# A change to a kernel

A Trainium2 kernel in raw Bass. Each change is traced through the code before it is run; then its result is given, and at the end why.

## The inputs

From the reference program:

~~~python
D_MODEL = 2048
BATCH = 1
SEQ = 256
DEPTH = 2
HEAD_DIM = 128
ROPE_THETA = 10000.0
NORM_EPS = 1e-6
A_HEADS = 8
A_WIDTH = A_HEADS * HEAD_DIM
DIL_CONFIGS = ((128, 1), (512, 4), (2048, 16))
B_HEADS = 4
B_VDIM = 2 * HEAD_DIM
B_WIDTH = B_HEADS * B_VDIM
Q_BLOCK = 128
C_HEADS = D_MODEL // HEAD_DIM
C_WIDTH = C_HEADS * HEAD_DIM
MOBA_BLOCK = 256
MOBA_TOPK = 3
MOBA_Q_CHUNK = 16
AB_IN = 3 * A_WIDTH + 3 * B_WIDTH + (A_WIDTH + B_WIDTH)
C_IN = 4 * C_WIDTH
N_AB = (DEPTH + 1) // 2
N_C = DEPTH // 2
DEPTH_2 = 1
GRID_W = 64
CTX_LEN = 256
EPS = 1e-6
D_SGU = D_MODEL // 4
SGU_HEADS = 4
SGU_HD = D_SGU // SGU_HEADS
SGU_CHUNK = 128
D_MLSTM = D_MODEL // 2
MLSTM_HEADS = 4
MLSTM_HD = D_MLSTM // MLSTM_HEADS
MLSTM_CHUNK = 128
QK_CONV = 3
D_POOL = D_MODEL // 4
POOL_WINDOWS = (2, 4, 8, 16)
POOL_GC = D_POOL // len(POOL_WINDOWS)
N_GATES = 2 * 2 * MLSTM_HEADS
OFF_U = 0
OFF_V = OFF_U + D_SGU
OFF_P = OFF_V + D_SGU
OFF_Q = OFF_P + D_POOL
OFF_O = OFF_Q + D_MLSTM
def setup_inputs(seed=0):
    out = dict(first_inputs(seed))
    for name, value in second_inputs(seed + 1).items():
        if name != "x":
            out[name + "_2"] = value
    return out
def setup_inputs(seed=0):
    import zlib
    import numpy as np
    out = dict(_drawn_inputs(seed))
    spreads = {}
    factors = {'norm_ab': 3.896,
     'subln_ab': 7.206,
     'norm_c': 8.0,
     'final_norm': 2.671,
     'ctx_2': 4.337,
     'c_ctx_2': 4.682,
     'ada_b_2': 2.958,
     'norm_mix_2': 4.111,
     'norm_ffn_2': 19.4,
     'sgu_norm_2': 8.0,
     'sgu_b_2': 4.645,
     'mlstm_norm_2': 41.325,
     'pool_scale_2': 3.379,
     'qk_conv_2': 3.021}
    for name, (base, spread) in spreads.items():
        noise = np.random.default_rng([zlib.crc32(name.encode()), seed]).standard_normal(out[name].shape)
        drawn = base * np.exp(spread * noise) if base else spread * noise
        out[name] = __import__('jax').numpy.asarray(drawn.astype(out[name].dtype))
    for name, factor in factors.items():
        out[name] = (out[name] * factor).astype(out[name].dtype)
    return out
~~~

## The kernel

This version passes the check below. Parts that the changes do not touch are left out, as marked.

~~~python
import math
from contextlib import ExitStack
import numpy as np
import concourse.bass as bass
from concourse import mybir
F32, F32R, BF16 = mybir.dt.float32, mybir.dt.float32r, mybir.dt.bfloat16
I32, U32 = mybir.dt.int32, mybir.dt.uint32
ALU, ACT, AX = mybir.AluOpType, mybir.ActivationFunctionType, mybir.AxisListType
P = 128
S = 256
T = S // P
D = 2048
K = D // P
# ... lines 14 to 21 left out
PRE = 4
# ... lines 23 to 61 left out
def kernel_body(nc, A, out):
    ctx = ExitStack()
    with ctx:
# ... lines 65 to 68 left out
        RAW_AT = XT_AT + 32768
        WS_AT = RAW_AT + 32768
# ... lines 71 to 90 left out
        ada_ring = at("ada_ring", [P, 2, D], RAW_AT + 16384)
# ... lines 92 to 111 left out
        c_col = const("c_col", [P, 2, K])
# ... lines 113 to 127 left out
        xc_hi, xc_lo = (at(n, [P, K, S], H_AT + 16384 + i * 32768, F32R) for i, n in enumerate(("xc_hi", "xc_lo")))
# ... lines 129 to 146 left out
        acc = [at(f"acc{i}", [P, D], WS_AT + 16384 + i * 8192) for i in range(2)] + [at(f"acc{i + 2}", [P, D], m_row1_at - 8192 + i * 8192) for i in range(2)]
        q_t = at("q_t", [P, 8, S], XT_AT)
        k_t = at("k_t", [P, 8, S], XT_AT + 8192)
        rows_of = [{n: at(f"row_c_{n}", [MH, 2, S], RAW_AT + 16384 + i * 2048) for i, n in enumerate(("i", "f", "b", "m", "a_true", "nm_true", "wk", "wp"))}]
        rows_of[0]["th"] = at("row_c_th", [MH, 2, S], rot_at)
        rows = {n: at(f"row_{n}", [MH, 2, S], XT_AT + 16384 + i * 2048) for i, n in enumerate(("i", "f", "b", "m", "a_true", "nm_true", "wk", "wp"))}
# ... lines 153 to 214 left out
        v_raw = [at(f"v_raw{i}", [P, D], o) for i, o in enumerate((WS_AT + 16384, WS_AT + 24576, first_const, first_const + 8192))]
# ... lines 216 to 231 left out
        ada_landed = [sem(f"ada_landed{i}") for i in range(2)]
        ada_used = sem("ada_used")
# ... lines 234 to 239 left out
        names = """silu_done acc_summed row_taken gates_multiplied ml_a ml_row ml_exp conv_turned convolved conv_silu conv_scaled
# ... lines 241 to 243 left out
            rings_free half_spread halves_read placed one_hot weights_taken values_free indices_copied values_high values_split values_multiplied vw_high vw_low gelued wg_ready idx_ready mix_squared mix_varied mix_rooted z_weighed y_turned y_high y_low row_summed rows_cleared bias_row_landed row_multiplied x_scaled mod_ready gates_added decays_spread coefs_taken k_turned cols_taken"""
        (silu_done, acc_summed, row_taken, gates_multiplied, ml_a, ml_row, ml_exp, conv_turned, convolved, conv_silu, conv_scaled,
# ... lines 246 to 248 left out
         rings_free, half_spread, halves_read, placed, one_hot, weights_taken, values_free, indices_copied, values_high, values_split, values_multiplied, vw_high, vw_low, gelued, wg_ready, idx_ready, mix_squared, mix_varied, mix_rooted, z_weighed, y_turned, y_high, y_low, row_summed, rows_cleared, bias_row_landed, row_multiplied, x_scaled, mod_ready, gates_added, decays_spread, coefs_taken, k_turned, cols_taken) = (sem(n) for n in names.split())
# ... lines 250 to 261 left out
            plan[name] = dict(n=n, c0=chunks, t0=tiles, **{"from": first})
            chunks += n * Q
            tiles += n + n % 2
        weights.update(ctx=A["w_in_2"][0], lat=A["w_in_2"][0], mix_out=A["w_out_2"][0], wq=A["peer_wq_2"][0])
        plan["ctx"]["to"] = K_AT
# ... lines 267 to 283 left out
                tile(n, lambda n: bass.ds(n * N + g.get("from", 0), N))
# ... lines 285 to 292 left out
        def take_h(act, g, n, s):
            act.wait_ge(chunk_multiplied, PRE + g["c0"] * KC + K * (n + 1))
            act.sem_inc(passed, 1)
            for t in range(T):
                last = act.activation(h[:, t, bass.ds(n * N + g.get("to", 0), N)], bank[:, 2 * s + t, :], ACT.Copy)
# ... lines 298 to 402 left out
                        k = g % GQ * 4 + j
                        act.activation(xf[:, g % 2, j * P:(j + 1) * P], bank[:, g % 3, j * P:(j + 1) * P], ACT.Identity,
                                       scale=scale[:, k:k + 1], bias=0.0 if shift is None else shift[:, k:k + 1])
                    act.drain()
                    act.wait_ge(part_scaled, s0 + g + 1)
                    src = xf[:, g % 2, :].rearrange("p (k n) -> p k n", k=4)
                act.activation(group(xt_hi, g), src, ACT.Copy).then_inc(hi_written, 1)
        def turn_dve(dve, v, scaled):
            def low(g):
                src = xf[:, g % 2, :].rearrange("p (k n) -> p k n", k=4) if scaled else turned(g)
                dve.wait_ge(hi_written, PRE + NG * v + g + 1)
                dve.tensor_tensor(group(xt_lo, g), src, group(xt_hi, g).bitcast(F32), ALU.subtract).then_inc(lo_written, 1)
            for g in range(NG):
                if scaled:
                    (scale, shift), s0 = scaled
                    f = xf[:, g % 2, 2 * P:].rearrange("p (k n) -> p k n", k=2)
                    c = slice(g % GQ * 4 + 2, g % GQ * 4 + 4)
                    dve.drain()
                    dve.wait_ge(blocks_turned, PRE + NG * v + g + 1)
                    last = dve.tensor_tensor(f, bank[:, 4 + g % 3, 0:2 * P].rearrange("p (k n) -> p k n", k=2), wide(scale[:, c].unsqueeze(2), [P, 2, P]), ALU.mult)
                    if shift is not None:
                        dve.drain()
                        last = dve.tensor_tensor(f, f, wide(shift[:, c].unsqueeze(2), [P, 2, P]), ALU.add)
                    last.then_inc(part_scaled, 1)
                    if g:
                        low(g - 1)
                else:
                    low(g)
            if scaled:
                low(NG - 1)
        def split_hi_act(act, g, s):
            q = s // KC
            if s % KC == 0:
                act.wait_ge(w_landed[q % RAW], 16 * (g["c0"] // RAW + q // RAW + 1))
            act.wait_ge(chunk_multiplied, PRE + g["c0"] * KC + s - WS + 1)
            act.activation(w_hi[:, s % WS, :], raw[:, q % RAW, s % KC, :], ACT.Copy).then_inc(hi_ready, 1)
        def split_lo_dve(dve, g, s):
            dve.wait_ge(hi_ready, PRE + g["c0"] * KC + s + 1)
            dve.tensor_tensor(w_lo[:, s % WS, :], raw[:, s // KC % RAW, s % KC, :],
                              w_hi[:, s % WS, :].bitcast(F32), ALU.subtract).then_inc(raw_used, 1)
        def multiply_pe(pe, g, s, n, kk, stationary):
            pe.wait_ge(raw_used, RAW * KC + g["c0"] * KC + s + 1)
            for t in range(T):
                o = bank[:, 2 * (n % 2) + t, :]
                a_hi, a_lo = stationary(kk, t)
                b_hi, b_lo = w_hi[:, s % WS, :], w_lo[:, s % WS, :]
                pe.matmul(o, a_hi, b_hi, start=kk == 0, stop=False, skip_group_check=True)
                pe.matmul(o, a_hi, b_lo, start=False, stop=False, skip_group_check=True)
                last = pe.matmul(o, a_lo, b_hi, start=False, stop=kk == K - 1, skip_group_check=True)
            last.then_inc(chunk_multiplied, 1)
        def xt_block(kk, t):
            return xt_hi[:, kk, t * P:(t + 1) * P], xt_lo[:, kk, t * P:(t + 1) * P]
        def ada_pool(pool):
            w = A["ada_w_2"][0].rearrange("(k p) n -> k p n", p=P)
# ... lines 457 to 480 stand in the diff
            o = acc[to][:, :]
            done = dve.scalar_tensor_tensor(o, ada_ring[:, i % 2, :], c_col[:, v, k:k + 1], o, ALU.mult, ALU.add)
            if last:
                done.then_inc(ada_used, 1)
        GROUPS = {
            "ab": [dict(kind="dilated", q=0, k=1024, v=2048, z=6144), dict(kind="dilated", q=512, k=1536, v=2560, z=6656),
                   dict(kind="difference", q=3072, k=4096, v=5120, z=7168), dict(kind="difference", q=3584, k=4608, v=5632, z=7680)],
            "c": [dict(kind="causal", q=512 * i, k=2048 + 512 * i, v=4096 + 512 * i, z=6144 + 512 * i) for i in range(4)],
        }
        LAYER = {n: dict(name=n, groups=GROUPS[n], into=plan[n + "_in"], out=plan[n + "_out"], p0=8 * i) for i, n in enumerate(("ab", "c"))}
        COLUMNS = ("z", "q", "k", "v")
        NEGATIVE = {"dilated": dil_neg, "difference": cau_neg, "causal": cau_neg}
        SCALE = HD ** -0.5
        W = (P, S)
        OFF = (0, P)
        LAM_INIT = 0.8 - 0.6 * math.exp(-0.3 * 0)
        LEAD = 5
        def pair(L, p):
            g = L["groups"][p // 2]
            return dict(kind=g["kind"], n=L["p0"] + p, tile=L["into"]["t0"] + 4 * (p // 2),
                        **{c: g[c] + 256 * (p % 2) for c in COLUMNS})
        def begins(L, p):
            return 64 * (p // 2) + 53 + (p % 2) * (16 if L["groups"][p // 2]["kind"] == "difference" else 14)
        def turns_y(L, p):
            return begins(L, p) + (20 if L["groups"][p // 2]["kind"] == "difference" else 16)
        def out_slot(s):
            if s < 28:
                return s // 14, s % 14
            if s < 32:
                return (s - 28) // 2, 14 + s % 2
            return s // 16, s % 16
        def layer_sp(sp, L):
            g = L["into"]
            w = weights[g["name"]].rearrange("(q k p) n -> q p k n", k=KC, p=P)
            for n in range(16):
                at_ = L["groups"][n // 4][COLUMNS[n % 4]]
                for q in range(Q):
                    c = g["c0"] + Q * n + q
                    sp.wait_ge(raw_used, KC * (c + 1))
                    sp.dma_start(raw[:, q % RAW, :, :], w[q][:, :, at_:at_ + N]).then_inc(w_landed[q % RAW], 16)
            g = L["out"]
            w = weights[g["name"]].rearrange("(q k p) n -> q p k n", k=KC, p=P)
            for i in range(4 * Q):
                n, kk = out_slot(KC * i)
                sp.wait_ge(raw_used, KC * (g["c0"] + i + 1))
                sp.dma_start(raw[:, i % RAW, :, :], w[kk // KC][:, :, n * N:(n + 1) * N]).then_inc(w_landed[i % RAW], 16)
        def layer_act(act, L):
            g = L["into"]
            for s in range(256):
                n, kk = s // K, s % K
                if n and kk == WS:
                    take_tile_act(act, L, n - 1)
                pairs_act(act, L, s)
                if L["name"] == "ab" and s == 14:
# ... lines 535 to 545 left out
            at_ = L["groups"][n // 4][COLUMNS[n % 4]]
            act.wait_ge(chunk_multiplied, PRE + g["c0"] * KC + K * (n + 1))
            for t in range(T):
                last = act.activation(h[:, t, at_:at_ + N], bank[:, 2 * (n % 2) + t, :], ACT.Silu if n % 4 == 0 else ACT.Copy)
            last.then_inc(evacuated, 1)
        def layer_pe(pe, L):
            g = L["into"]
            for s in range(256):
                n, kk = s // K, s % K
                if kk == 0:
                    pe.wait_ge(evacuated, PRE + g["t0"] + n - 1)
                pairs_pe(pe, L, s)
                if L["name"] == "ab" and s == 8:
                    lam_pe(pe)
                multiply_pe(pe, g, s, n, kk, xt_block)
            g = L["out"]
            def y_block(kk, t):
                pr = pair(L, kk // 2)
                o = kk % 2 * P
                return h_r[:, t, pr["q"] + o:pr["q"] + o + P], h_r[:, t, pr["k"] + o:pr["k"] + o + P]
            for s in range(64):
                n, kk = out_slot(s)
                if kk == 0:
                    pe.wait_ge(evacuated, PRE + g["t0"] + n - 1)
                pairs_pe(pe, L, 256 + s)
                if L["name"] == "ab" and s in (38, 42):
                    sum_cols_pe(pe, (s - 38) // 4, (s - 38) // 4, 0)
                if L["name"] == "c" and s in (10, 22):
                    pe.wait_ge(shifted, PRE + L["p0"] + 8)
                    sum_cols_pe(pe, (s - 10) // 12, (s - 10) // 12, 1)
                if L["name"] == "c":
                    ctx_norm_pe(pe, s)
                if n == 0 and kk % 2 == 0:
                    pe.wait_ge(y_low, L["p0"] + kk // 2 + 1)
                multiply_pe(pe, g, s, n, kk, y_block)
        def layer_dve(dve, L):
            g = L["into"]
            ab = L["name"] == "ab"
            for i in range(2):
                dve.memset(acc[i][:, :], 0.0)
            for s in range(256):
                pairs_dve(dve, L, s)
                split_lo_dve(dve, g, s)
                i = s // 64
                if ab and s == 18:
                    lam_dve(dve)
                if ab and s % 64 in ADA_SLOTS:
                    j = 8 * i + ADA_SLOTS.index(s % 64)
                    modulate(dve, j // 2, j % 2, j // 2, j % 2, j % 2 == 1)
                if not ab and s % 64 in ADA_SLOTS_C:
                    j = ADA_SLOTS_C.index(s % 64)
                    if j % 5 == 4:
                        modulate(dve, 24 + 6 * i + 2 + j // 5 * 3, 0, 8 + 2 * i + j // 5, 2)
                    else:
# ... lines 600 to 607 stand in the diff
                if s in (34, 36, 52):
                    take_residual(dve, g, (34, 36, 52).index(s))
                if ab and s == 46:
                    for v in range(2):
                        sum_cols_dve(dve, v, 0)
# ... lines 613 to 620 stand in the diff
                            last = dve.scalar_tensor_tensor(mod[:, i, :], m_col[:, v * 6 + 1, :], 1.0, g_mix[:, :], ALU.add, ALU.mult)
# ... lines 622 to 639 stand in the diff
            for t in range(T):
                o = x[:, t, n * N:(n + 1) * N]
                last = dve.tensor_tensor(o, bank[:, 2 * (n % 2) + t, :], o, ALU.add)
            last.then_inc(evacuated, 1)
        def pairs_pe(pe, L, s):
            for p in range(8):
                b = begins(L, p)
                if s == b:
                    turn_qk_pe(pe, L, p)
                if s == b + 3:
                    score_pe(pe, L, p)
                if s == b + 10:
                    turn_p_pe(pe, L, p)
                if s == b + 13:
                    mix_pe(pe, L, p)
                if s == turns_y(L, p):
                    turn_y_pe(pe, L, p)
        def pairs_act(act, L, s):
            for p in range(8):
                b = begins(L, p) + LEAD
                if s == b:
                    copy_qk_act(act, L, p)
                if s == b + 5:
                    exp_act(act, L, p)
                if s == b + 10:
                    copy_p_act(act, L, p)
                if s == b + 13 and L["groups"][p // 2]["kind"] == "difference":
                    square_act(act, L, p)
                if s == b + 15 and L["groups"][p // 2]["kind"] == "difference":
                    root_act(act, p)
                if s == turns_y(L, p) + LEAD:
                    y_high_act(act, L, p)
        def pairs_dve(dve, L, s):
            for p in range(8):
                b = begins(L, p) + LEAD
                r = s - 64 * (p // 2) - 4 * (p % 2)
                if r == 38:
                    rope_dve(dve, L, p, "q")
                if r == 54:
                    rope_dve(dve, L, p, "k")
                if s == b + 3:
                    shift_dve(dve, L, p)
                if s == b + 7:
                    weigh_dve(dve, L, p)
                if s == b + 14 and L["groups"][p // 2]["kind"] == "difference":
                    vary_dve(dve, p)
                if s == turns_y(L, p) + LEAD - 3:
                    out_dve(dve, L, p)
                if s == turns_y(L, p) + LEAD + 1:
                    y_low_dve(dve, L, p)
        def rope_dve(dve, L, p, c):
            pr = pair(L, p)
            src = h[:, :, pr[c]:pr[c] + 256].rearrange("p t (h d) -> p t h d", h=2)
            r = rot[:, :, :].rearrange("p t (h d) -> p t h d", h=2)
# ... lines 694 to 696 left out
            dve.wait_ge(evacuated, PRE + pr["tile"] + COLUMNS.index(c) + 1)
# ... lines 698 to 703 left out
        def turn_qk_pe(pe, L, p):
# ... lines 705 to 709 left out
            for i, c in enumerate("qk"):
# ... lines 711 to 813 left out
        def weigh_z_pool(pool, i):
            if LAYER["ab"]["groups"][i]["kind"] == "difference":
                pr = pair(LAYER["ab"], 2 * i)
# ... lines 817 to 823 left out
                newton(dve, stat[:, 26:28], stat[:, 24:26], stat[:, 22:24], stat[:, 28:30])
                dve.drain()
                dve.tensor_scalar(stat[:, 30:32], stat[:, 26:28], 1.0 - LAM_INIT, None, ALU.mult)
                dve.drain()
                dve.wait_ge(z_weighed, p // 2 - 1)
                for t in range(T):
                    z = h[:, t, pr["z"]:pr["z"] + 256]
                    last = dve.scalar_tensor_tensor(z, bank[:, 6, t * 256:(t + 1) * 256], stat[:, 30 + t:31 + t], z, ALU.mult, ALU.mult)
            else:
                dve.wait_ge(mixed, PRE + pr["n"] + 1)
                for t in range(T):
                    for hh in range(2):
                        z = h[:, t, pr["z"] + hh * HD:pr["z"] + (hh + 1) * HD]
                        last = dve.scalar_tensor_tensor(z, bank[:, 6, t * 256 + hh * HD:t * 256 + (hh + 1) * HD],
                                                        stat[:, 12 + 2 * t + hh:13 + 2 * t + hh], z, ALU.mult, ALU.mult)
            last.then_inc(mix_taken, 1)
        def turn_y_pe(pe, L, p):
            pr = pair(L, p)
            pe.wait_ge(mix_taken, PRE + pr["n"] + 1)
            if p % 2 == 0:
                pe.wait_ge(qk_copied, PRE + pr["n"] + 2)
            for t in range(T):
                for j in range(2):
                    last = pe.transpose(bank[:, 4, (2 * t + j) * P:(2 * t + j + 1) * P], h[:, t, pr["z"] + j * P:pr["z"] + (j + 1) * P], eye[:, :])
            last.then_inc(y_turned, 1)
        def y_high_act(act, L, p):
            pr = pair(L, p)
            act.wait_ge(y_turned, pr["n"] + 1)
            act.activation(h_r[:, :, pr["q"]:pr["q"] + 256], bank[:, 4, :].rearrange("p (t n) -> p t n", t=T), ACT.Copy).then_inc(y_high, 1)
        def y_low_dve(dve, L, p):
            pr = pair(L, p)
            dve.wait_ge(y_high, pr["n"] + 1)
            dve.tensor_tensor(h_r[:, :, pr["k"]:pr["k"] + 256], bank[:, 4, :].rearrange("p (t n) -> p t n", t=T),
                              h_r[:, :, pr["q"]:pr["q"] + 256].bitcast(F32), ALU.subtract).then_inc(y_low, 1)
        def lam_pe(pe):
            pe.wait_ge(aux_ready, 1)
            pe.matmul(bank[:, 7, 0:2], ones[:, :], lam[:, 0:2], start=True, stop=True).then_inc(aux_summed, 1)
        def lam_act(act):
            act.wait_ge(aux_summed, 1)
            act.activation(lam[:, 0:2], bank[:, 7, 0:2], ACT.Exp).then_inc(aux_summed, 1)
        def lam_dve(dve):
            dve.wait_ge(aux_summed, 2)
            dve.tensor_tensor(lam[:, 3:4], lam[:, 1:2], lam[:, 0:1], ALU.subtract)
            dve.drain()
            dve.tensor_scalar(lam[:, 2:3], lam[:, 3:4], -LAM_INIT, None, ALU.add)
        def sum_cols_pe(pe, i, v, g):
            pe.wait_ge(ada_used, PRE + {0: 16, 1: 48, 3: 64, 4: 80}[g])
            for kk in range(K):
                o = (v * 6 + g) * K + kk
                last = pe.matmul(bank[:, 7 - v, o:o + 1], acc[i][:, kk * P:(kk + 1) * P], ones[:, 0:1], start=True, stop=True)
            last.then_inc(acc_summed, 1)
        def sum_cols_dve(dve, v, g):
            dve.wait_ge(acc_summed, {(0, 0): 1, (1, 0): 2, (0, 1): 3, (1, 1): 4, (0, 3): 5, (0, 4): 6}[v, g])
            o = (v * 6 + g) * K
# ... lines 878 to 884 stand in the diff
        def take_row_act(act, i):
            act.wait_ge(row_multiplied, i + 1)
            act.activation(m_row[i][:, :].rearrange("p (c n) -> p c n", c=4), bank[:, 4:8, :], ACT.Copy).then_inc(row_taken, 1)
        LAT_TILES = (O_AT, O_AT + N, K_AT, K_AT + N, VM_AT, VM_AT + N, Q_AT, Q_AT + N, U_AT, V_AT, PL_AT)
        CTX_K, CTX_VM = 0, 1024
        def block_turn_pe(pe, v, g, src):
            if g >= 4:
                pe.wait_ge(hi_written, PRE + NG * v + g - 3)
            for j in range(4):
                kk = (g % GQ) * 4 + j
                last = pe.transpose(bank[:, 4 + g % 4, j * P:(j + 1) * P], src[:, g // GQ, kk * P:(kk + 1) * P], eye[:, :])
            last.then_inc(blocks_turned, 1)
        def block_high_act(act, v, g, scale, shift, high):
            act.wait_ge(blocks_turned, PRE + NG * v + g + 1)
            if g >= 2:
                act.wait_ge(lo_written, PRE + NG * v + g - 1)
            for j in range(4):
                k = g % GQ * 4 + j
                act.activation(xg[:, g % 2, j * P:(j + 1) * P], bank[:, 4 + g % 4, j * P:(j + 1) * P], ACT.Identity,
                               scale=scale[:, k:k + 1], bias=shift[:, k:k + 1])
            act.drain()
            act.activation(group(high, g), xg[:, g % 2, :].rearrange("p (k n) -> p k n", k=4), ACT.Copy).then_inc(hi_written, 1)
        def block_low_dve(dve, v, g, high, low):
            dve.wait_ge(hi_written, PRE + NG * v + g + 1)
            dve.tensor_tensor(group(low, g), xg[:, g % 2, :].rearrange("p (k n) -> p k n", k=4),
                              group(high, g).bitcast(F32), ALU.subtract).then_inc(lo_written, 1)
        def square_first_act(act, src, spare):
            act.activation(spare[:, 0, :], src[:, 0, :], ACT.Square, accum_out=small[:, 0:1]).then_inc(act_step, 1)
        def square_second_dve(dve, u, src, spare):
            dve.tensor_tensor_reduce(spare[:, 1, :], src[:, 1, :], src[:, 1, :], 1.0, 0.0, ALU.mult, ALU.add, small[:, 1:2])
            dve.drain()
            dve.wait_ge(act_step, PRE + 2 * u + 1)
            dve.tensor_scalar(small[:, 2:2 + T], small[:, 0:T], 1.0 / D, EPS, ALU.mult, ALU.add).then_inc(norm_step, 1)
        def root_both_act(act, u):
            act.wait_ge(norm_step, PRE + 3 * u + 1)
            act.activation(small[:, 4:4 + T], small[:, 2:2 + T], ACT.Sqrt).then_inc(act_step, 1)
        def root_both_dve(dve, u):
            dve.wait_ge(act_step, PRE + 2 * u + 2)
            newton(dve, small[:, 6:6 + T], small[:, 4:4 + T], small[:, 2:2 + T], small[:, 62:62 + T])
            dve.drain().then_inc(norm_step, 2)
        def normalise_one_act(act, u, t, src, to):
            act.wait_ge(norm_step, PRE + 3 * u + 3)
            act.activation(to[:, t, :], src[:, t, :], ACT.Copy, scale=small[:, 6 + t:7 + t]).then_inc(second_ready, 1)
        def ctx_norm_act(act, s):
            if s == 5:
                act.dma_start(ctx_raw[:, :, :], A["ctx_2"][0].rearrange("(t p) d -> p t d", p=P)).then_inc(ctx_landed, 16)
            if s == 16:
                act.wait_ge(ctx_landed, 16)
                square_first_act(act, ctx_raw, ctx_xn)
            if s == 23:
                root_both_act(act, 2)
            if s == 28:
                act.dma_start(row_w[:, :], A["final_norm"].partition_broadcast(P)).then_inc(aux_landed, 16)
                for dst, src in ((flip, "flip"), (order_neg, "order_neg"), (conv_w, "qk_conv_2"), (sgu_b, "sgu_b_2")):
# ... lines 939 to 976 left out
        def ctx_gemm_act(act):
            g = plan["ctx"]
            for s in range(4 * K):
# ... lines 980 to 982 left out
                if s == 2:
                    act.wait_ge(evacuated, PRE + g["t0"])
                    act.wait_ge(ada_used, PRE + 56)
# ... lines 986 to 1007 left out
        def ctx_gemm_dve(dve):
            g = plan["ctx"]
            for s in range(4 * K):
                split_lo_dve(dve, g, s)
                if s == 3:
                    dve.wait_ge(ada_used, PRE + 56)
# ... lines 1014 to 1036 left out
        def lat_gemm_sp(sp):
            g = plan["lat"]
            w = weights["lat"].rearrange("(q k p) n -> q p k n", k=KC, p=P)
            for n, at_ in enumerate(LAT_TILES):
# ... lines 1041 to 1065 left out
                    ctx_update_pe(pe, (s - 67) // 2)
                multiply_pe(pe, g, s, n, kk, xt_block)
        def lat_gemm_act(act):
            g = plan["lat"]
            for s in range(11 * K):
                n, kk = s // K, s % K
                if kk == WS:
                    if n == 0:
                        take_ctx_act(act, 3)
                    else:
                        take_lat_act(act, n - 1)
                if s == 15:
                    ml_rows_act(act, 0, 0)
                if s == 19:
                    ml_rows_act(act, 0, 1)
                if s == 34:
                    ml_rows_act(act, 0, 2)
                if s >= 43 and s % 2 == 1 and s <= 57:
                    ctx_conv_silu_act(act, (s - 43) // 2)
                if s >= 39 and s % 2 == 1 and s <= 53:
                    ctx_conv_act(act, (s - 39) // 2)
                if 61 <= s < 65:
                    ctx_cols_act(act, s - 61)
                if s >= 69 and s % 2 == 1 and s <= 99:
                    ctx_weigh_act(act, (s - 69) // 2)
                if s == 104:
                    act.wait_ge(rows_cleared, 2)
                    act.dma_start(acc[3][0:1, :], A["ada_b_rows"][:, 1, :]).then_inc(bias_row_landed, 16)
                split_hi_act(act, g, s)
            take_lat_act(act, 10)
            act.sem_inc(evacuated, 1)
        def take_lat_act(act, n):
            if n == 6:
                act.wait_ge(upd_multiplied, 16)
            act.wait_ge(chunk_multiplied, PRE + plan["lat"]["c0"] * KC + K * (n + 1))
            for t in range(T):
                last = act.activation(h[:, t, LAT_TILES[n]:LAT_TILES[n] + N], bank[:, 2 * (n % 2) + t, :], ACT.Copy)
            last.then_inc(evacuated, 1)
        def lat_gemm_dve(dve):
            g = plan["lat"]
            scans = ml_rows_dve(dve, 0)
            for s in range(11 * K):
                split_lo_dve(dve, g, s)
                if s == 8:
                    gates_dve(dve, 0)
                if s in (12, 17) or 22 <= s < 30 or s == 37:
                    next(scans, None)
                if s == 44:
                    dve.memset(h[:, 0, 5632:5632 + 8 * (MD + 1)], 0.0)
                if s == 50:
                    dve.memset(h[:, 1, 5632:5632 + 8 * (MD + 1)], 0.0)
                if s >= 41 and s % 2 == 1 and s <= 55:
                    ctx_conv_dve(dve, (s - 41) // 2)
                if s == 67:
# ... lines 1120 to 1136 stand in the diff
            for kk in range(K):
                a_hi, a_lo = ctx_block(kk, t)
                o = bank[:, 4 + t, 0:32]
                pe.matmul(o, a_hi, wg_parts[:, kk, :], start=kk == 0, stop=False, skip_group_check=True)
                last = pe.matmul(o[:, 0:16], a_lo, wg_parts[:, kk, 0:16], start=False, stop=kk == K - 1, skip_group_check=True)
            if t:
                last.then_inc(gates_multiplied, 1)
        def ctx_conv_pe(pe, i):
            if i == 0:
                pe.wait_ge(evacuated, PRE + plan["lat"]["t0"])
                pe.wait_ge(ml_row, 1)
            if i >= 4:
                pe.wait_ge(convolved, i - 3)
            for t in range(T):
                last = pe.transpose(bank[:, 4 + i % 4, t * P:(t + 1) * P], h[:, t, CTX_K + i * P:CTX_K + (i + 1) * P], eye[:, :])
            last.then_inc(conv_turned, 1)
        def ctx_conv_act(act, i):
            if i == 0:
                act.wait_ge(ctx_landed, 80)
            act.drain()
            act.wait_ge(conv_turned, i + 1)
            act.activation(conv_c[i % 2][:, :], bank[:, 4 + i % 4, 0:S], ACT.Copy, scale=conv_w[:, 8 + i, 1:2]).then_inc(conv_scaled, 1)
        def ctx_conv_dve(dve, i):
            src, dst = bank[:, 4 + i % 4, 0:S], conv_c[i % 2]
            dve.wait_ge(conv_scaled, i + 1)
            dve.scalar_tensor_tensor(dst[:, 1:S], src[:, 0:S - 1], conv_w[:, 8 + i, 0:1], dst[:, 1:S], ALU.mult, ALU.add)
            dve.drain()
            dve.scalar_tensor_tensor(dst[:, 0:S - 1], src[:, 1:S], conv_w[:, 8 + i, 2:3], dst[:, 0:S - 1], ALU.mult, ALU.add).then_inc(convolved, 1)
        def ctx_conv_silu_act(act, i):
            act.wait_ge(convolved, i + 1)
            act.activation(k_tc[:, i, :], conv_c[i % 2][:, :], ACT.Silu).then_inc(conv_silu, 1)
        def ctx_cols_pe(pe, g):
            t, half = g // 2, g % 2
            pe.wait_ge(conv_silu, 8)
            for j in range(4):
                last = pe.transpose(bank[:, 4 + g, j * P:(j + 1) * P], k_tc[:, half * 4 + j, t * P:(t + 1) * P], eye[:, :])
            last.then_inc(k_turned, 1)
        def ctx_cols_act(act, g):
            t, half = g // 2, g % 2
            act.wait_ge(k_turned, g + 1)
            act.activation(h[:, t, CTX_K + half * N:CTX_K + (half + 1) * N], bank[:, 4 + g, :], ACT.Copy, scale=MD ** -0.5).then_inc(cols_taken, 1)
        def ctx_coefs_pe(pe):
            pe.wait_ge(ml_exp, 3)
            pe.wait_ge(decays_spread, 1)
            pe.wait_ge(cols_taken, 1)
            for d in range(2):
                for t in range(T):
                    o = d * 8 + t * 4
                    pe.matmul(bank[:, 4, o:o + 4], rows_of[0]["wk"][:, d, t * P:(t + 1) * P], eye[0:MH, 0:MH], start=True, stop=True)
            pe.matmul(bank[:, 4, 48:64], ones[0:MH, :], decay_x[:, :, :].rearrange("h c n -> h (c n)"), start=True, stop=True).then_inc(ml_a, 1)
        def ctx_unit(j):
            return units(j // 8)[j % 8]
        def ctx_weigh_act(act, j):
            d, t, hh = ctx_unit(j)
            if j == 0:
# ... lines 1192 to 1318 left out
        def conv_pe(pe, c0, out):
            for i, (at_, _, _, _) in enumerate(conv_blocks(out)):
# ... lines 1321 to 1325 left out
        def conv_dve(dve, c0, out):
            for i, (_, _, _, b) in enumerate(conv_blocks(out)):
# ... lines 1328 to 1344 left out
        def ml_cols_pe(pe, u):
# ... lines 1346 to 1349 left out
            for q, n in enumerate(("wk", "wp", "i")):
# ... lines 1351 to 1370 left out
        def update_act(act, w0, ci):
            for j, (d, t, hh) in enumerate(units(ci)):
# ... lines 1373 to 1375 left out
        def update_pe(pe, w0, ci):
            for j, (d, t, hh) in enumerate(units(ci)):
# ... lines 1378 to 1384 left out
        def update_dve(dve, w0, ci):
            for j, (d, t, hh) in enumerate(units(ci)):
# ... lines 1387 to 1684 left out
        def best_pairs(dve, t, heads):
# ... lines 1686 to 1689 left out
            yield from top16(dve, [(cand[t][:, j, :], less2[t][:, i, :], best_v[:, t, j, :], best_i[:, t, j, :]) for i, j in enumerate(heads)])
# ... lines 1691 to 1969 left out
        def pe_program(pe):
# ... lines 1971 to 1978 left out
            layer_pe(pe, LAYER["ab"])
# ... lines 1980 to 2019 left out
        def act_program(act):
# ... lines 2021 to 2026 left out
            act.activation(c_col[:, :, :], c_col[:, :, :], ACT.Silu).then_inc(silu_done, 1)
            end_of_stage(act, "act")
            act.wait_ge(rows_cleared, 1)
            act.dma_start(acc[2][0:1, :], A["ada_b_rows"][:, 0, :]).then_inc(bias_row_landed, 16)
            layer_act(act, LAYER["ab"])
# ... lines 2032 to 2079 left out
            act.dma_start(last_w[:, :], A["norm_final_2"].partition_broadcast(P)).then_inc(aux_landed, 16)
            rstd_act(act, x, 6)
            end_of_stage(act, "act")
        def dve_program(dve):
            dve.sem_inc(raw_used, RAW * KC)
            dve.sem_inc(halves_read, 2 * PRE)
            for s_ in (evacuated, norm_step, lo_written, roped, shifted, weighed, mix_taken, one_hot, values_split, vw_low, ada_used):
                dve.sem_inc(s_, PRE)
            dve.memset(ones[:, :], 1.0)
            dve.memset(acc[2][:, :], 0.0).then_inc(rows_cleared, 1)
            dve.wait_ge(const_landed, 16 * 16)
            dve.tensor_tensor(lam[:, 0:1], lam_in[:, 0:1], lam_in[:, 1:2], ALU.mult)
            dve.tensor_tensor(lam[:, 1:2], lam_in[:, 2:3], lam_in[:, 3:4], ALU.mult)
            dve.drain().then_inc(aux_ready, 1)
            dve.wait_ge(x_landed, 16)
            normalise_dve(dve, 0, x)
            turn_dve(dve, 0, ((g_ab, None), 0))
            end_of_stage(dve, "dve")
            dve.wait_ge(silu_done, 1)
            layer_dve(dve, LAYER["ab"])
            end_of_stage(dve, "dve")
            normalise_dve(dve, 1, x)
            turn_dve(dve, 1, ((g_c, None), NG))
            end_of_stage(dve, "dve")
            layer_dve(dve, LAYER["c"])
            ctx_gemm_dve(dve)
            lat_gemm_dve(dve)
            gates_dve(dve, 1)
            sum_cols_dve(dve, 0, 4)
            sum_cols_dve(dve, 0, 3)
            dve.drain()
            dve.scalar_tensor_tensor(mod[:, 2, :], m_col[:, 4, :], 1.0, g_ffn[:, :], ALU.add, ALU.mult)
            end_of_stage(dve, "dve")
            for _ in ml_rows_dve(dve, 1):
                pass
            conv_dve(dve, 8, True)
            end_of_stage(dve, "dve")
            mixers_dve(dve)
            end_of_stage(dve, "dve")
            ml_cols_dve(dve, 1)
            end_of_stage(dve, "dve")
            unit_dve(dve, 0)
            end_of_stage(dve, "dve")
            update_dve(dve, 16, 0)
            end_of_stage(dve, "dve")
            unit_dve(dve, 1)
            end_of_stage(dve, "dve")
            ml_out_dve(dve)
            end_of_stage(dve, "dve")
            turn_dve(dve, 4, None)
            end_of_stage(dve, "dve")
            g = plan["mix_out"]
            for s in range(4 * K):
                n, kk = s // K, s % K
                split_lo_dve(dve, g, s)
# ... lines 2135 to 2143 stand in the diff
            normalise_dve(dve, 5, x)
            turn_dve(dve, 5, ((mod[:, 2, :], m_col[:, 3, :]), 2 * NG))
            end_of_stage(dve, "dve")
            hf_dve(dve)
            end_of_stage(dve, "dve")
            wq_dve(dve)
            choose_dve(dve)
            dve.sem_inc(rings_free, 1)
            experts_dve(dve)
            end_of_stage(dve, "dve")
            dve.sem_inc(values_free, 1)
            values_dve(dve)
            end_of_stage(dve, "dve")
            rstd_dve(dve, 6, x)
            dve.wait_ge(aux_landed, 16 * 8)
            for t in range(T):
                dve.scalar_tensor_tensor(x[:, t, :], x[:, t, :], small[:, 6 + t:7 + t], last_w[:, :], ALU.mult, ALU.mult)
            end_of_stage(dve, "dve")
        aux_ready, aux_summed, ctx_landed, keys_landed = (sem(n) for n in ("aux_ready", "aux_summed", "ctx_landed", "keys_landed"))
        TOTAL = [0]
        @block.vector
        def _(dve):
            dve_program(dve)
            TOTAL[0] = stages["dve"]
        @block.tensor
        def _(pe):
            pe_program(pe)
        @block.scalar
        def _(act):
            act_program(act)
        @block.gpsimd
        def _(pool):
            ada_pool(pool)
            experts_pool(pool)
        @block.sync
        def _(sp):
            sp.dma_start(x[:, :, :], A["x"][0].rearrange("(t p) d -> p t d", p=P)).then_inc(x_landed, 16)
            for dst, src in ((eye, "eye"), (rope_cos, "rope_cos"), (rope_sin, "rope_sin"), (dil_neg, "dilated_neg"),
                             (dil_count, "dilated_count"), (cau_neg, "causal_neg"), (g_ab, "norm_ab"), (g_c, "norm_c"),
                             (lam_in, "lam_ab"), (c_col, "c_cols"), (ada_bias, "ada_b_cols"), (g_mix, "norm_mix_2"),
                             (g_ffn, "norm_ffn_2"), (wg, "w_gates")):
                ap = dst[:, :, :] if len(dst.shape) == 3 else dst[:, :]
                sp.dma_start(ap, A[src]).then_inc(const_landed, 16)
            sp.dma_start(gate_b[:, :], A["b_gate_2"].partition_broadcast(P)).then_inc(const_landed, 16)
            sp.dma_start(subln[:, :], A["subln_ab"].rearrange("a n -> (a n)").partition_broadcast(P)).then_inc(const_landed, 16)
            for name in ("ab", "c"):
                layer_sp(sp, LAYER[name])
            stream_sp(sp, plan["ctx"])
            lat_gemm_sp(sp)
            for name in ("mix_out", "wq"):
                stream_sp(sp, plan[name])
            experts_sp(sp)
            values_sp(sp)
            sp.wait_ge(stage_done, 3 * TOTAL[0])
            sp.dma_start(out[0].rearrange("(t p) d -> p t d", p=P), x[:, :, :]).then_inc(out_stored, 16)
# ... lines 2199 to 2230 left out
~~~

## The check

Each version is built for the chip and then run in the instruction-level simulator with its race detector on. The run must end, and the outputs must be finite and agree with the reference within bounds. A version can fail by a data race, a semaphore race, a deadlock, NaN or inf, wrong values, a read of memory that it has not written, or a refusal by the build. The simulator fills memory that was never written with NaN and refuses most reads of bytes that still belong to an earlier tile.

## Change 1, to the kernel above

~~~diff
--- before.py
+++ after.py
@@ -457,24 +457,36 @@
             def load(i, g, k):
                 pool.wait_ge(ada_used, PRE + i - 1)
                 pool.dma_start(ada_ring[:, i % 2, :], w[k, :, g * D:(g + 1) * D]).then_inc(ada_landed[i % 2], 16)
+            pool.wait_ge(rows_cleared, 1)
             for k in range(K):
                 load(k, 0, k)
                 if k % 4 == 3:
                     weigh_z_pool(pool, k // 4)
-            for k in range(8):
-                load(16 + k, 2, k)
+            pool.wait_ge(bias_row_landed, 16)
+            modulations_pool(pool, load, [(16 + k, 2, k, 2) for k in range(8)])
             for i in range(4):
                 for j, (g, k) in enumerate(((1, 4 * i), (1, 4 * i + 1), (2, 8 + 2 * i), (1, 4 * i + 2), (1, 4 * i + 3), (2, 9 + 2 * i))):
                     load(24 + 6 * i + j, g, k)
-            for k in range(8):
-                load(48 + k, 3, k)
+            pool.wait_ge(acc_summed, 3)
+            modulations_pool(pool, load, [(48 + k, 3, k, 0) for k in range(8)])
             pool.wait_ge(ml_a, 2)
-            for k in range(8, K):
-                load(48 + k, 3, k)
-            for k in range(K):
-                load(64 + k, 4, k)
-            for k in range(K):
-                load(80 + k, 5, k)
+            modulations_pool(pool, load, [(56 + k, 3, 8 + k, 0) for k in range(8)] + [(64 + k, 4, k, 1) for k in range(K)])
+            pool.wait_ge(bias_row_landed, 32)
+            modulations_pool(pool, load, [(80 + k, 5, k, 3) for k in range(K)])
+        def modulations_pool(pool, load, steps):
+            load(*steps[0][:3])
+            for n, (i, g, k, to) in enumerate(steps):
+                if n + 1 < len(steps):
+                    load(*steps[n + 1][:3])
+                pool.wait_ge(ada_landed[i % 2], 16 * (i // 2 + 1))
+                pool.wait_ge(ada_used, PRE + i)
+                w, o = ada_ring[:, i % 2, :], acc[to][:, :]
+                if to < 2 and k == 0:
+                    pool.tensor_scalar(o, w, c_col[:, 0, 0:1], None, ALU.mult).then_inc(ada_used, 1)
+                else:
+                    pool.tensor_scalar(w, w, c_col[:, 0, k:k + 1], None, ALU.mult)
+                    pool.drain()
+                    pool.tensor_tensor(o, o, w, ALU.add).then_inc(ada_used, 1)
         def modulate(dve, i, v, k, to, last=True):
             dve.drain()
             dve.wait_ge(ada_landed[i % 2], 16 * (i // 2 + 1))
@@ -600,8 +612,6 @@
                         k = j // 5 * 2 + j % 5 // 2
                         modulate(dve, 24 + 6 * i + j // 5 * 3 + j % 5 // 2, j % 2 if j < 5 else (j - 5) % 2, 4 * i + k, j % 2 if j < 5 else (j - 5) % 2,
                                  (j % 5) % 2 == 1)
-            if not ab:
-                dve.drain().then_inc(row_summed, 1)
             g = L["out"]
             for s in range(64):
                 pairs_dve(dve, L, 256 + s)
@@ -613,8 +623,6 @@
                 if not ab:
                     if s in (16, 28):
                         sum_cols_dve(dve, (s - 16) // 12, 1)
-                    if s == 17:
-                        dve.memset(acc[0][:, :], 0.0)
                     if s == 28:
                         dve.drain()
                         for i, v in enumerate((1, 0)):
@@ -622,18 +630,10 @@
                         last.then_inc(mod_ready, 1)
                     ctx_norm_dve(dve, s)
                 split_lo_dve(dve, g, s)
-                if ab and s == 6:
-                    dve.wait_ge(bias_row_landed, 16)
-                if ab and s % 8 == 7:
-                    modulate(dve, 16 + s // 8, 0, s // 8, 2)
-                if not ab and s in ADA_SLOTS_OUT:
-                    k = ADA_SLOTS_OUT.index(s)
-                    modulate(dve, 48 + k, 0, k, 0)
             if not ab:
                 ctx_norm_dve(dve, 64)
             take_residual(dve, g, 3)
         ADA_SLOTS_C = (4, 14, 18, 24, 28, 31, 34, 46, 49, 62)
-        ADA_SLOTS_OUT = (18, 22, 31, 38, 42, 46, 54, 58)
         ADA_SLOTS = (4, 18, 28, 31, 34, 46, 49, 62)
         def take_residual(dve, g, n):
             dve.wait_ge(chunk_multiplied, PRE + g["c0"] * KC + {0: 30, 1: 32, 2: 48, 3: 64}[n])
@@ -878,7 +878,7 @@
             dve.tensor_tensor(m_col[:, v * 6 + g, :], bank[:, 7 - v, o:o + K], ada_bias[:, g, :], ALU.add)
         def sum_row_pe(pe, i):
             pe.wait_ge(bias_row_landed, 16 * (i - 1))
-            pe.wait_ge(row_summed, i - 1)
+            pe.wait_ge(ada_used, PRE + 48 * (i - 1))
             for c in range(4):
                 last = pe.matmul(bank[:, 4 + c, :], ones[:, :], acc[i][:, c * 512:(c + 1) * 512], start=True, stop=True)
             last.then_inc(row_multiplied, 1)
@@ -1120,17 +1120,10 @@
                     dve.wait_ge(ml_a, 2)
                     dve.tensor_copy(col[:, 0:16], bank[:, 4, 0:16])
                     dve.tensor_copy(col[:, 48:64], bank[:, 4, 48:64]).then_inc(coefs_taken, 1)
-                    dve.memset(acc[1][:, :], 0.0)
                 if s == 68:
                     dve.memset(acc[3][:, :], 0.0).then_inc(rows_cleared, 1)
                 if s >= 72 and s % 2 == 0 and s <= 102:
                     ctx_update_dve(dve, (s - 72) // 2)
-                for i in range(28):
-                    if s == 72 + i * 11 // 3:
-                        if i == 24:
-                            dve.wait_ge(bias_row_landed, 32)
-                        grp, k = (3, 8 + i) if i < 8 else (4, i - 8) if i < 24 else (5, i - 24)
-                        modulate(dve, 56 + i, 0, k, {3: 0, 4: 1, 5: 3}[grp])
         def ctx_gates_pe(pe, t):
             if t == 0:
                 pe.wait_ge(wg_ready, 2)
@@ -2135,9 +2128,6 @@
                 if n and kk == WS - 1:
                     dve.wait_ge(chunk_multiplied, PRE + g["c0"] * KC + K * n)
                     take_gated(dve, n - 1, (n - 1) % 2)
-                if s % 5 == 1 and s < 60:
-                    modulate(dve, 84 + s // 5, 0, 4 + s // 5, 3)
-            dve.drain().then_inc(row_summed, 1)
             dve.wait_ge(chunk_multiplied, PRE + g["c0"] * KC + K * 4)
             take_gated(dve, 3, 1)
             end_of_stage(dve, "dve")
~~~

### Trace

1. The hunks, in order.
- `ada_pool`: Pool waits on `rows_cleared`, `bias_row_landed`, `acc_summed` and `ml_a`. The new `modulations_pool` does steps i = 16..23 (acc[2]), 48..55 and 56..63 (acc[0]), 64..79 (acc[1]) and 80..95 (acc[3]) on Pool, incrementing `ada_used`.
- `layer_dve`: the first `row_summed` increment, the memset of acc[0], the wait for `bias_row_landed` 16, the modulations 16..23 and 48..55, and `ADA_SLOTS_OUT` go.
- `sum_row_pe`: `row_summed` becomes `ada_used >= PRE + 48 * (i - 1)`.
- `lat_gemm_dve`: the memset of acc[1], the wait for 32 and modulations 56..83 go.
- `dve_program`: modulations 84..95 and the second `row_summed` increment go.

2. Counting. DVE does 0..15 in layer ab (`j // 2` for j = 0..31) and 24..47 in layer c (24 + 6i + 0..5). Pool does 16..23 and 48..95. Each step increments `ada_used` once, so the total is PRE + 96 with PRE = 4. `sum_row_pe(3)` waits for PRE + 96 and `sum_row_pe(2)` for PRE + 48. The table in `sum_cols_pe`, {16, 48, 64, 80}, still matches the ends of groups 0, 1, 3 and 4.

3. First Pool trip. `load(16)` waits for PRE + 15; slot 0 was last read by step 14. `load(17)` waits for PRE + 16, so step 15 has released slot 1. Compute 16 waits for `ada_landed[0] >= 16 * 9 = 144`; the even loads 0..16 are nine, so the count is right. It also waits for PRE + 16. The multiply is in place in the ring, `pool.drain()` separates it from the add, and the add increments to PRE + 17. `load(18)` then needs PRE + 17, so slot 0 is not overwritten under compute 16.

4. Middle and last trips of this call. Compute 19 waits for PRE + 19, which makes the add of step 18 complete before acc[2] is read again. At n = 7, i = 23, no load follows inside the helper. Compute 23 waits for PRE + 23 and reads and writes slot 1.

5. Is c_col ready on Pool? Pool does not wait on `silu_done`, but PRE + 16 comes from DVE steps issued after `dve.wait_ge(silu_done, 1)`. Closed. acc[2] was cleared before `rows_cleared`, the ACT DMA waits for that, and Pool waits for `bias_row_landed` 16. Closed.

6. Operands: FP32 SBUF tiles with a [P, 1] scalar and an elementwise add, nothing in PSUM. Pool may do these. Each core works on its own partitions, and the drain stands between the two dependent instructions.

7. Handover from Pool to DVE at 23 to 24. After the add of step 23 is issued, the next Pool work is `load(24, 1, 0)`, whose wait is `pool.wait_ge(ada_used, PRE + i - 1)`, that is PRE + 23. Compute 22 already reached that value. Does anything make the increment of step 23 precede the DMA of step 24? No wait for PRE + 24 stands between them. The Trainium skill's GPSIMD page says consecutive Pool instructions are not a barrier: a core starts the next instruction when its own share is done, and completion only gates what waits on the semaphore. So DMA 24 may go out while the add of 23 is unfinished.

8. Following that on DVE: `modulate` for step 24 waits for `ada_landed[0] >= 16 * 13`, which DMA 24 supplies, and has no wait on `ada_used`. Its add increments `ada_used`. Hence the increments of Pool step 23 and DVE step 24 have no ordering edge between them. The next Pool wait is `load(25)`, `ada_used >= PRE + 24`. With steps 0..22 at PRE + 23, either Pool 23 or DVE 24 can meet it.

9. Does another chain order DVE 24 after Pool 23? PE in layer ab waits only for PRE + 16 in `sum_cols_pe`. The last stage count printed, `3 * TOTAL[0]`, points to three compute engines without Pool, and no Pool call to `end_of_stage` is printed. DVE starts layer c after its own stages; none of the printed waits observes PRE + 24. If DVE 24 met the wait, `load(25)` would write slot 1 while the add of step 23 still reads it. In time layer c begins much later than this, but that is a matter of speed and not of an edge. Before the change all increments of `ada_used` were on DVE in order, so the wait had one meaning.

10. Handover 15 to 16: compute 16 waits for PRE + 16, which needs all DVE steps. Handover 47 to 48: `pool.wait_ge(acc_summed, 3)` follows `sum_cols_pe` of group 1, which waits for PRE + 48. Both are ordered.

11. acc[0] at step 48: it is written by `tensor_scalar` for `to < 2 and k == 0`, so the removed memset is not missed. `acc_summed` 3 comes after PE has read acc[0]. The same form initialises acc[1] at step 64. The second read of acc[1] by PE precedes the PE work that brings `ml_a` to 2, and matmuls complete in program order. Closed on the printed lines; other tenants of these bytes before the old memset are in lines left out.

12. The ring against `row_c_*`: both start at `RAW_AT + 16384` and span 16384 bytes. The ctx stage waits for PRE + 56, by which time Pool has finished step 55 and issued no load of 56. `load(56)` stands behind `ml_a` 2, as before. Closed.

13. Steps 56..79 are one list: step 63 is k = 15 into acc[0], step 64 is k = 0 into acc[1]. Step 80 waits for `bias_row_landed` 32, which follows the memset of acc[3] and the ACT DMA at s == 104. Only Pool increments in this part. No cycle: these Pool waits need PE, ACT and DVE work that comes before any use of group 3, 4 or 5.

14. `sum_row_pe`: acc[2] is last written by DVE in layer c, so PRE + 48 covers it. acc[3] is complete at PRE + 96. The places of the calls are left out.

15. Weighing. Arithmetic, initial values and liveness hold. The one fault found is at 23 to 24: two engines increment `ada_used` without order, and `load(25)` can be met by either. A semaphore race is forecast. It depends on the detector not treating the issue order on Pool as completion; if it does, the version passes. A data race on ring slot 1 is the consequence that ranks next.

Verdict before the run: it fails with a semaphore race (chance of passing: 42 in 100).

### Result

The version failed with a semaphore race.

~~~text
SemaphoreRace: DVE (I-1520) increments semaphore 116:ada_used from 28 to 29 and is not ordered after Pool (I-20114)'s wait for it >= 28, which can be met by Pool (I-20110) (incremented it to 28) and also by this update: on hardware the wait may pass after either.
~~~

## Trying a fix

Steps 7 to 9. With PRE = 4, Pool I-20114's wait for 28 is `load(25)`, Pool I-20110's increment is step 23 and DVE I-1520's, to 29, is step 24. Pool must wait for PRE + 24 before it issues `load(24)`, whose landing releases DVE.

~~~diff
--- before.py
+++ after.py
@@ -465,4 +465,5 @@
             pool.wait_ge(bias_row_landed, 16)
             modulations_pool(pool, load, [(16 + k, 2, k, 2) for k in range(8)])
+            pool.wait_ge(ada_used, PRE + 24)
             for i in range(4):
                 for j, (g, k) in enumerate(((1, 4 * i), (1, 4 * i + 1), (2, 8 + 2 * i), (1, 4 * i + 2), (1, 4 * i + 3), (2, 9 + 2 * i))):
~~~

Step 23 now completes before DMA 24 is issued, and DVE's increment to 29 follows that landing, so it is ordered after the increment to 28. No cycle arises: steps 0 to 23 suffice for the wait. The other handovers are ordered, and after step 48 only Pool increments. The remaining risk is a hidden fault in later stages, where earlier users of the bytes of acc[0] or acc[1] may stand in left-out lines. Chance of passing: 77 in 100.

The patched version passed the check.

The run confirms the forecast: the race is gone and no hidden fault shows. The patched version was not run on a chip. The patch cures the fault by supplying the missing edge; Pool still does the steps that the change moved to it. It gives up one overlap, the issue of `load(24)` while step 23's add is unfinished. The printed lines show no other handover that needs the wait.

## Why change 1 failed

The rule: an increment that a wait did not count is safe when it is ordered after the wait, or after the increments that the wait counted. While DVE made them all, its program order gave this.

On a chip the overwrite of slot 1 is possible, not certain: DVE reaches layer c late, and the Trainium skill's TensorE page calls GPSIMD strict FIFO only per Q7 core (not run).

The trace in hindsight. The forecast was right. Steps 7 and 8 decided it. The result settles the doubt in step 15 about the detector: Pool's issue order does not count as completion. Steps 9, 11 and 14 leaned on left-out lines; the message bears out step 9, since no order was found. The overwrite of ring slot 1 named in steps 9 and 15 is excluded in the patched version, as DMA 24 now follows step 23's increment.

To carry over. When part of a series of increments on one semaphore moves to a second engine, check at each handover that the first increment of the new engine is ordered after the increments that an open wait counts, or else after that wait itself, and that issuing a DMA is not taken for the completion of earlier work.
